# A change to a kernel

A Trainium2 kernel in raw Bass. Each change is traced through the code before it is run; then its result is given, and at the end why.

## The inputs

From the reference program:

~~~python
D_MODEL = 1024
BATCH = 1
SEQ = 256
DEPTH = 2
MEM_TOKENS = 256
GRID_W = 64
A_HEADS = 4
A_HEAD_DIM = D_MODEL // 8
A_WIDTH = A_HEADS * A_HEAD_DIM
A_CONV = 5
A_CHUNK = 128
B_HEADS = 8
B_HEAD_DIM = D_MODEL // 16
B_WIDTH = B_HEADS * B_HEAD_DIM
NA_ROWS = 8
NA_COLS = 16
C_HEADS = 8
C_HEAD_DIM = D_MODEL // 16
C_WIDTH = C_HEADS * 2 * C_HEAD_DIM
Q_BLOCK = 128
X_HEADS = 4
X_HEAD_DIM = D_MODEL // X_HEADS
FFN_HIDDEN = -(-8 * D_MODEL // (3 * 256)) * 256
ROPE_THETA = 10000.0
LN_EPS = 1e-5
DEEPNORM_ALPHA = (2 * DEPTH) ** 0.25
DEEPNORM_BETA = (8 * DEPTH) ** -0.25
N_EVEN = (DEPTH + 1) // 2
N_ODD = DEPTH // 2
EVEN_IN = 4 * A_WIDTH + 4 * A_HEADS + 3 * B_WIDTH
STATE_NEG = -1e30
MEM_LEN = 256
BLOCK_Q = 128
H_A = 8
DH_A = 64
DC_A = 128
H_IDX = 8
DH_IDX = 64
TOPK_MAX = 256
H_SB = 8
DH_SB = 64
C_CONV = 512
CONV_W = 3
W_A = H_A * DH_A
W_SB = H_SB * DH_SB
W_BRANCH = 512
N_BRANCH = 3
H_X = 4
DH_X = 128
D_FF = 2816
N_BUCKETS = 32
MAX_DISTANCE = 128
N_LN = 4
def setup_inputs(seed=0):
    out = dict(first_inputs(seed))
    for name, value in second_inputs(seed + 1).items():
        if name != "x":
            out[name + "_2"] = value
    return out
def setup_inputs(seed=0):
    import zlib
    import numpy as np
    out = dict(_drawn_inputs(seed))
    spreads = {}
    factors = {'even_rpb': 8.0,
     'odd_lambda': 6.864,
     'odd_subln_g': 7.336,
     'b_gate_2': 8.0,
     'kv_norm_g_2': 8.0,
     'rel_bias_2': 8.0}
    for name, (base, spread) in spreads.items():
        noise = np.random.default_rng([zlib.crc32(name.encode()), seed]).standard_normal(out[name].shape)
        drawn = base * np.exp(spread * noise) if base else spread * noise
        out[name] = __import__('jax').numpy.asarray(drawn.astype(out[name].dtype))
    for name, factor in factors.items():
        out[name] = (out[name] * factor).astype(out[name].dtype)
    return out
~~~

## The kernel

This version passes the check below. Parts that the changes do not touch are left out, as marked.

~~~python
from contextlib import ExitStack
import numpy as np
import concourse.bass as bass
from concourse import mybir
F32 = mybir.dt.float32
F32R = mybir.dt.float32r
ALU = mybir.AluOpType
ACT = mybir.ActivationFunctionType
AX = mybir.AxisListType.X
P = 128
D = 1024
KC = D // P
S = 256
TB = S // P
TILE = 2048
RAW, PARTS = 3, 3
FFN = 2816
HC = FFN // P
# ... lines 19 to 27 left out
CONST = {}
# ... lines 29 to 70 left out
def program(nc, ctx, A, out, LAST=14):
    def sb(name, shape, dt=F32, on=None):
        return (on or ctx).enter_context(nc.sbuf_tensor(name, shape, dt))
    def sem(name):
        return ctx.enter_context(nc.semaphore(name))
    x = sb("x", [P, TB, D])
    z = sb("z", [P, TB, D])
    xh = sb("xh", [P, KC, S], F32R)
    xl = sb("xl", [P, KC, S], F32R)
    st = ExitStack()
    btab = sb("btab", [P, 8, 512], F32, st)
    st.close()
    st = ExitStack()
    gs = sb("gs", [P, 8, 512], F32, st)
    st.close()
    oh = sb("oh", [P, KC, S], F32R)
    ol = sb("ol", [P, KC, S], F32R)
    raw = sb("raw", [P, RAW, TILE])
    wh = sb("wh", [P, PARTS, TILE], F32R)
    wl = sb("wl", [P, PARTS, TILE], F32R)
# ... lines 91 to 103 stand in the diff
    st = ExitStack()
    hh = sb("hh", [P, HC, S], F32R, st)
    hl = sb("hl", [P, HC, S], F32R, st)
    gate_s = sb("gate_s", [P, 2, 512], F32, st)
    hid = sb("hid", [P, 2, 512], F32, st)
    st.close()
    st = ExitStack()
# ... lines 111 to 117 left out
    st = ExitStack()
# ... lines 119 to 139 left out
    st = ExitStack()
# ... lines 141 to 143 left out
    st = ExitStack()
# ... lines 145 to 148 left out
    dv = sb("dv", [P, TB, D], F32, st)
# ... lines 150 to 155 left out
    st = ExitStack()
# ... lines 157 to 167 left out
    vs = sb("vs", [P, TB, 512], F32, st)
# ... lines 169 to 184 left out
    rpb_d = nc.dram_tensor("rpb_rows", [64, 8 * 7 * P], F32, kind="Internal").ap()
    bias_d = nc.dram_tensor("bias_rows", [P, 8 * 512], F32, kind="Internal").ap()
    ps = [ctx.enter_context(nc.psum_tensor(f"bank{b}", [P, 512], F32)) for b in range(8)]
    bank_full = [sem(f"bank_full{b}") for b in range(8)]
    bank_free = [sem(f"bank_free{b}") for b in range(8)]
    raw_full = [sem(f"raw_full{r}") for r in range(RAW)]
    out_stored = sem("out_stored")
    named = {}
    def sig(name):
        if name not in named:
# ... lines 195 to 200 stand in the diff
    turn = {"acc": 0, "work": 0}
    halves = {}
    def result(name):
        b, n, _, _ = where[name]
        return ps[b], b, n
    SUB = []
    for layer in range(2):
        for kind in (("even", "odd")[layer], "cross", "ffn"):
            SUB.append((kind, 1, layer, 0))
    for layer in range(2):
        for kind, which in (("ffn", 0), ("merge", 0), ("cross", 0), ("ffn", 1)):
# ... lines 212 to 218 left out
    def ffn_weights(block_no, layer, which):
        if block_no == 1:
            return A["ffn_w_gu"][layer], A["ffn_w_down"][layer]
        return A["ffn_w_in_2"][layer, which], A["ffn_w_out_2"][layer, which]
    def norm_of(j):
        kind, blk, layer, which = SUB[j]
        if blk == 1:
            return A["ln_g"][layer, j % 3], A["ln_b"][layer, j % 3], 1.0
        n = (j - 6) % 4
        return A["ln_g_2"][layer, n], A["ln_b_2"][layer, n], 0.5 if kind == "ffn" else 1.0
    def cross_of(blk, layer):
        if blk == 1:
            return A["mem"][0], A["mem_wq"][layer], A["mem_wkv"][layer], A["mem_wo"][layer], 2
# ... lines 232 to 237 stand in the diff
        b, _, _, freed = where[half_names[n - 1]] if in_banks[n - 1] else (None,) * 4
        if in_banks[n - 1]:
            eng.wait_ge(bank_free[b], freed)
        else:
# ... lines 242 to 244 left out
    def _(pe):
        owed = [0]
        counted = [0]
        def mm(o, a, b, start, stop, full=None, transpose=False):
            ins = pe.transpose(o, a, b) if transpose else pe.matmul(o, a, b, start=start, stop=stop)
            if full is not None:
                bank = where[full][0]
                where[full][2] = min(len(weight_tiles) - 1, counted[0])
                ins.then_inc(bank_full[bank], 1)
            elif owed[0]:
                ins.then_inc(sig("weights_used"), owed[0])
                counted[0] += owed[0]
                owed[0] = 0
        def take(name, ring="work", frees=1):
            b = turn[ring] % 4 + (4 if ring == "work" else 0)
            turn[ring] += 1
            if given[b]:
                pe.wait_ge(bank_free[b], given[b])
            given[b] += frees
            uses[b] += 1
            assert name not in where, name
            where[name] = [b, uses[b], 0, given[b]]
            return ps[b]
# ... lines 268 to 282 stand in the diff
            mm(o, ah, bh, False, last, full)
        def parts(name, in_bank=True):
            halves[name] = len(halves)
            half_names.append(name)
            copies.append((copies[-1] if copies else 0) + (not in_bank))
# ... lines 288 to 305 stand in the diff
                if k0 == 0:
                    for name in names:
                        take(name, ring)
# ... lines 309 to 316 stand in the diff
                        three(o[t][:, 0:width], sh[:, k0 + k, tok], sl[:, k0 + k, tok], h[:, k, :], l[:, k, :],
                              k0 + k == 0, last, names[t] if last else None)
                owed[0] += 1
        def to_T(name, src, ring="work"):
            o = take(name, ring)
            for c in range(4):
                mm(o[:, c * P:c * P + P], src[:, c * P:c * P + P], ident[:, :], True, True,
                   name if c == 3 else None, transpose=True)
        def x_to_T(i, blocks=range(TB)):
            for t in blocks:
                if i == 0:
                    pe.wait_ge(sig("x_loaded"), 16)
                for half in range(2):
                    if i:
                        pe.wait_ge(sig("x_ready"), 4 * (i - 1) + 2 * t + half + 1)
                    to_T(("xT", i, t, half), x[:, t, half * 512:half * 512 + 512])
                    parts(("xT", i, t, half))
        def mem_to_T(j):
            mem_no[0] += 1
            pe.wait_ge(sig("mem_loaded"), 16 * mem_no[0])
            for t in range(TB):
                for half in range(2):
                    to_T(("memT", j, t, half), mem_n[:, t, half * 512:half * 512 + 512])
                    parts(("memT", j, t, half))
        def y_tile(j, W, half, k0, kc):
# ... lines 342 to 347 stand in the diff
            name = ("y", j, t, half)
            o = ps[where[name][0]]
            for k in range(k0, min(k0 + 4, kc)):
                tok = slice(t * P, t * P + P)
                three(o[:, :], sh[:, k, tok], sl[:, k, tok], h[:, k - k0, :], l[:, k - k0, :], k == 0, k == kc - 1,
                      name if k == kc - 1 else None)
        def y_step(j, W, half, k0, kc, sh, sl):
            tile = y_tile(j, W, half, k0, kc)
            for t in range(TB):
                y_products(j, t, half, k0, kc, sh, sl, tile)
            owed[0] += 1
        def out_proj(j, W, kc, sh, sl, need=None, steps=None):
            if steps is None:
                steps = [(half, k0) for half in range(2) for k0 in range(0, kc, 4)]
# ... lines 362 to 369 left out
            tiles = []
            for half, k0 in steps[len(steps) - held:]:
                if need:
                    need(min(k0 + 4, kc))
                tiles.append(y_tile(j, W, half, k0, kc))
                y_products(j, 0, half, k0, kc, sh, sl, tiles[-1])
            for i, (half, k0) in enumerate(steps[len(steps) - held:]):
                if i == held - 1 and j + 1 < LAST:
                    x_to_T(j + 1, [0])
                y_products(j, 1, half, k0, kc, sh, sl, tiles[i])
                owed[0] += 1
# ... lines 381 to 387 stand in the diff
            proj_T(("bgate", l_, n, i), [A["w_mix_in_2"][l_][:, c0:c0 + S]], KC, xh, xl)
        def conv_tile(l_, i):
            what, c0 = (("cc", 3272), ("ch", 3784), ("cb", 2760))[i % 3]
            n = i // 3
            proj_T((what, l_, n), [A["w_mix_in_2"][l_][:, c0 + n * S:c0 + n * S + S]], KC, xh, xl)
            if what == "cb":
                parts(("yc", l_, n), in_bank=False)
# ... lines 395 to 397 left out
        def cross_kv(j):
            _, blk, layer, _ = SUB[j]
            _, _, wkv, _, c = cross_of(blk, layer)
            await_parts()
# ... lines 402 to 417 left out
        def cross(j):
            _, blk, layer, _ = SUB[j]
            _, wq, _, wo, c = cross_of(blk, layer)
            await_parts()
# ... lines 422 to 426 left out
            steps = [(half, k0) for k0 in range(0, 4 * c, 4) for half in range(2)]
            for t in range(4 + 3):
# ... lines 429 to 440 left out
                if c == 2 and t == 5:
                    await_parts(base + 2)
                    y_step(j, wo, *steps[0], 4 * c, oh, ol)
                if t >= 3:
                    u = t - 3
                    await_read(("T", unit[0] + u))
                    o = take(("O", unit[0] + u), "work" if c == 2 and u >= 2 else "acc")
                    for i in range(c):
                        for kb in range(TB):
                            mm(o[:, i * S:i * S + S], xv[:, kb, (c * u + i) * P:(c * u + i + 1) * P],
                               probT[:, u % 2, kb * S:kb * S + S], kb == 0, kb == 1,
                               ("O", unit[0] + u) if i == c - 1 and kb == 1 else None)
                    parts(("O", unit[0] + u))
            unit[0] += 4
            out_proj(j, wo, 4 * c, oh, ol, steps=steps[c - 1:], need=lambda k: await_parts(base + k // c))
        def ffn(j):
# ... lines 457 to 464 stand in the diff
        def even(j):
            W = A["even_w_in"][0]
            await_parts()
            h, l = weights([W[:, 2048:2064]], KC)
            o = take("gates")
            for t in range(TB):
                for k in range(KC):
                    tok = slice(t * P, t * P + P)
                    three(o[:, t * 16:t * 16 + 16], xh[:, k, tok], xl[:, k, tok], h[:, k, :], l[:, k, :],
# ... lines 474 to 569 left out
            for t in range(8 + 3):
# ... lines 571 to 582 left out
                if t in (1, 3):
                    await_parts(mlstm_parts)
                    y_step(j, A["even_w_out"][0], t // 2, 0, KC, oh, ol)
            unit[0] += 8
            await_parts()
            out_proj(j, A["even_w_out"][0], KC, oh, ol, steps=[(0, 4), (1, 4)])
        def heads_out(name, u, v_of, p_of, ring="acc"):
            o = take(name, ring) if u % 2 == 0 else ps[where[name][0]]
            r = slice(64 * (u % 2), 64 * (u % 2) + 64)
            for kb in range(TB):
                mm(o[r, 0:S], v_of(kb), p_of(kb), kb == 0, kb == 1, name if u % 2 and kb == 1 else None)
            if u % 2:
                parts(name)
        def odd(j):
            W = A["odd_w_in"][0]
# ... lines 598 to 604 stand in the diff
                    pe.wait_ge(sig("odd_loaded"), 16)
                o = take(("rot", i), "acc")
                mm(o[:, :], oc[:, 0:P], rs[:, i % 2, :], True, True, ("rot", i))
            def values(half, steps=None):
                proj_N([("dv", t, half) for t in range(TB)], W, 2048 + half * 512, 512, KC, xh, xl, steps,
                       ("work", "acc")[half])
            def normed_to_T(units):
                for u in units:
                    pe.wait_ge(sig("diff_normed"), u + 1)
                    o = take(("OT", u))
                    for tb in range(TB):
                        mm(o[:, tb * P:tb * P + P], on[:, u, tb, :], ident[:, :], True, True,
                           ("OT", u) if tb == 1 else None, transpose=True)
                    parts(("OT", u), in_bank=False)
            rope_tile(0)
            rope_tile(1)
# ... lines 621 to 627 stand in the diff
                    buf = (prob, logit)[u % 2]
                    transposed_probs(u, lambda tb, kb: buf[:, 0, tb * S + kb * P:tb * S + kb * P + P])
                if t + 2 < 8:
                    rotate(t + 2)
                if t < 8:
                    pe.wait_ge(sig("rope_done"), 2 * (t // 2) + 2)
                    for c in range(2):
                        r = slice(64 * c, 64 * c + 64)
                        o = take(("S", unit[0] + t, c))
# ... lines 637 to 643 left out
                if t >= 3:
                    u = t - 3
                    await_read(("T", unit[0] + u), ("dv", 0, u // 4), ("dv", 1, u // 4))
# ... lines 647 to 654 left out
            await_parts()
            y_step(j, wo, 0, 0, KC, oh, ol)
            normed_to_T(range(4, 8))
            y_step(j, wo, 1, 0, KC, oh, ol)
            unit[0] += 8
            await_parts()
            out_proj(j, wo, KC, oh, ol, steps=[(0, 4), (1, 4)])
# ... lines 662 to 668 stand in the diff
                three(o[:, 0:S], h[:, k, 0:P], l[:, k, 0:P], xh[:, k, :], xl[:, k, :], k == 0, k == KC - 1,
                      ("ik", l_) if k == KC - 1 else None)
            o = take(("iw", l_))
            for t in range(TB):
                for k in range(KC):
                    tok = slice(t * P, t * P + P)
                    three(o[:, t * 8:t * 8 + 8], xh[:, k, tok], xl[:, k, tok], h[:, k, P:P + 8], l[:, k, P:P + 8],
                          k == 0, k == KC - 1, ("iw", l_) if t == 1 and k == KC - 1 else None)
            owed[0] += 1
# ... lines 678 to 693 left out
            for n in range(2):
                proj_T(("qs", l_, n), [W[:, 1224 + n * S:1224 + n * S + S]], KC, xh, xl)
            for n in range(2):
                proj_T(("ks", l_, n), [W[:, 1736 + n * S:1736 + n * S + S]], KC, xh, xl)
            await_read(*[(what, l_, n) for what in ("qs", "ks") for n in range(2)])
            pe.wait_ge(sig("merge_loaded"), 32 * (l_ + 1))
            for pair in range(4 + 1):
                for t in range(2 * pair, min(2 * pair + 2, 8)):
                    r = slice(64 * (t % 2), 64 * (t % 2) + 64)
                    o = take(("z", l_, t))
# ... lines 704 to 712 stand in the diff
                        heads_out(("yb", l_, pair - 1), u, lambda kb: vs[:, kb, u * 64:u * 64 + 64],
                                  lambda kb: probT[:, u % 2, kb * S:kb * S + S])
                if pair < 4:
                    filler(l_, 2 * pair)
                    for u in (2 * pair, 2 * pair + 1):
                        pe.wait_ge(sig("softplus_masked"), 8 * l_ + u + 1)
                        o = take(("later", l_, u))
                        sp = prob[:, u % 2, :]
                        mm(o[:, 0:S], tge[:, :], sp[:, 0:S], True, False)
                        mm(o[:, 0:S], ones[:, :], sp[:, S:2 * S], False, True)
# ... lines 723 to 763 left out
            for n in range(4):
                for pos, i in enumerate(BRANCHES):
                    if 3 * n + pos >= 8:
                        gate_tile(l_, 3 * n + pos)
                    if n == 0:
                        await_parts(base if i == 0 else stick_parts)
# ... lines 770 to 772 left out
            await_parts(base + 2)
            y_step(j, wo, 0, 0, KC, oh, ol)
            y_step(j, wo, 1, 0, KC, oh, ol)
            await_parts()
            out_proj(j, wo, KC, oh, ol, steps=[(0, 4), (1, 4)])
        unit = [0]
        mem_no = [0]
        tri_le, tri_ge = ec[:, 0:P], ec[:, P:2 * P]
        pe.wait_ge(sig("ident_loaded"), 16)
        x_to_T(0)
        program_of = {"even": even, "odd": odd, "merge": merge, "cross": cross, "ffn": ffn}
# ... lines 784 to 793 stand in the diff
        tile = [0]
        step = [0]
        high_no = [0]
        unit = [0]
        def split_to(n):
# ... lines 799 to 808 stand in the diff
        def get(name, look=PARTS - 1):
            b, n, _, _ = where[name]
            ahead(name, look)
            act.wait_ge(bank_full[b], n)
            return ps[b]
        def await_read(name):
            act.wait_ge(bank_free[where[name][0]], where[name][3])
        def free(name, ins):
            ins.then_inc(bank_free[where[name][0]], 1)
# ... lines 818 to 821 left out
        def high(name, dst, src):
            assert halves[name] == high_no[0], name
            high_no[0] += 1
            act.activation(dst, src, ACT.Copy).then_inc(sig("part_high"), 1)
        def wait(name, n):
            act.wait_ge(sig(name), n)
        def quad(ap):
            return ap.rearrange("p (c s) -> p c s", c=4)
        def two(ap):
            return ap.rearrange("p (c s) -> p c s", c=2)
        def x_to_T(i, blocks=range(TB)):
            for t in blocks:
                for half in range(2):
                    o = get(("xT", i, t, half), 1 if i == 0 or len(blocks) < TB else PARTS - 1)
                    high(("xT", i, t, half), xh[:, half * 4:half * 4 + 4, t * P:t * P + P], quad(o[:, :]))
# ... lines 837 to 842 stand in the diff
                    x_to_T(j + 1, [t])
        def out_proj(j):
            if cross_after(j):
                for t in range(TB):
                    for half in range(2):
                        name = ("memT", j + 1, t, half)
                        high(name, mh[:, half * 4:half * 4 + 4, t * P:t * P + P], quad(get(name)[:, :]))
            norm(j)
            if cross_after(j):
                c = cross_of(SUB[j + 1][1], 0)[4]
# ... lines 853 to 857 left out
        def exps(g, src, dst, k0=0):
# ... lines 859 to 867 left out
        def softmax(n_units, biased, after, beside=None):
# ... lines 869 to 891 left out
        def cross(j):
# ... lines 893 to 902 left out
            def after(u):
                name = ("O", base + u)
                o = get(name)
                high(name, oh[:, c * u:c * u + c, :], o[:, 0:c * S].rearrange("p (c s) -> p c s", c=c))
            for n in range(c):
                query(n)
# ... lines 909 to 919 stand in the diff
            out_proj(j)
        def even(j):
            for n in range(4):
                o = get(("aqk", n))
                if n == 0:
                    wait("pads_set", 1)
                free(("aqk", n),
                       act.activation(cpad[:, 2 * n:2 * n + 2, 2:2 + S], two(o[:, :]), ACT.Copy))
# ... lines 928 to 946 left out
            act.activation(qkT[:, :, :], qkT[:, :, :], ACT.Silu).then_inc(sig("silu_done"), 1)
# ... lines 948 to 983 left out
        def odd(j):
# ... lines 985 to 993 left out
            def deviations(half):
                wait("diff_var", half + 1)
                v = slice(8 * half, 8 * half + 8)
                act.activation(oss[:, 1, v], oss[:, 0, v], ACT.Sqrt).then_inc(sig("diff_std"), 1)
            def normed(u):
                ahead(("OT", u))
                await_read(("OT", u))
                high(("OT", u), oh[:, u, :], osq[:, u % 2, :])
            def values(half):
                for t in range(TB):
# ... lines 1004 to 1012 stand in the diff
                if t < 8:
                    g = unit[0] + t
                    for c in range(2):
                        src = get(("S", g, c))
                        wait("neg_max", g + 1)
                        free(("S", g, c), exps(g, src, (prob, logit)[t % 2][:, c, :], k0=2 * c))
                if t + 3 < 8:
                    rope_tile(t + 3)
                if t == 6:
                    values(1)
# ... lines 1023 to 1049 left out
        def conv_tile(l_, i):
            n = i // 3
            if i % 3 == 0:
                o = get(("cc", l_, n))
                if n:
                    wait("part_low", copies[halves[("yc", l_, 0)]])
# ... lines 1056 to 1063 left out
        def merge(j):
# ... lines 1065 to 1091 left out
            for pair in range(4 + 1):
                if pair < 4:
                    for u in (0, 1):
                        o = get(("z", l_, 2 * pair + u))
                        if pair and u == 0:
                            wait("stick_probs", 4 * l_ + pair)
# ... lines 1098 to 1105 left out
                if pair < 4:
                    filler(l_, 2 * pair)
                    ahead(("later", l_, 2 * pair + 1))
                    await_read(("later", l_, 2 * pair))
                    await_read(("later", l_, 2 * pair + 1))
# ... lines 1111 to 1145 left out
        for j, (kind, _, _, _) in enumerate(SUB[:LAST]):
            program_of[kind](j)
    @block.vector
    def _(dve):
# ... lines 1150 to 1152 left out
        unit = [0]
        biased_no = [0]
        def split_to(n):
            while tile[0] <= min(n, len(weight_tiles) - 1):
# ... lines 1157 to 1167 stand in the diff
            split_to(where[name][2] + look)
        def get(name, look=PARTS - 1):
            b, n, _, _ = where[name]
            ahead(name, look)
            dve.wait_ge(bank_full[b], n)
            return ps[b]
        def free(name, ins):
            ins.then_inc(bank_free[where[name][0]], 1)
        def await_read(name):
            dve.wait_ge(bank_free[where[name][0]], where[name][3])
        def wait(name, n):
            dve.wait_ge(sig(name), n)
# ... lines 1180 to 1183 left out
        def low(name, dst, src, hi, from_bank=True):
            assert halves[name] == low_no[0], name
            low_no[0] += 1
            wait("part_high", low_no[0])
            assert in_banks[low_no[0] - 1] == from_bank, name
            ins = dve.tensor_tensor(dst, src, hi.bitcast(F32), ALU.subtract)
            if from_bank:
                free(name, ins)
            else:
                ins.then_inc(sig("part_low"), 1)
        def copy_used(name):
            wait("part_low", copies[halves[name]])
        def quad(ap):
            return ap.rearrange("p (c s) -> p c s", c=4)
        def two(ap):
            return ap.rearrange("p (c s) -> p c s", c=2)
        def along(v, n):
            return v.unsqueeze(2).broadcast_to([P, v.shape[1], n])
        def x_to_T(i, blocks=range(TB)):
            for t in blocks:
                for half in range(2):
                    name = ("xT", i, t, half)
                    o = get(name, 1 if i == 0 or len(blocks) < TB else PARTS - 1)
                    c = slice(half * 4, half * 4 + 4)
                    low(name, xl[:, c, t * P:t * P + P], quad(o[:, :]), xh[:, c, t * P:t * P + P])
        def out_proj(j):
            _, _, c = norm_of(j)
# ... lines 1211 to 1216 stand in the diff
                link(dve.bn_stats(stat[:, t, half, :], z[:, t, f]))
            by_block = not cross_after(j) and SUB[j][0] != "ffn"
            if not by_block:
# ... lines 1220 to 1276 left out
                free(("S", g), dve.tensor_tensor(logit[:, g % 2, :], o[:, :], bias_of(g), ALU.add))
# ... lines 1278 to 1291 left out
        def cross(j):
            c = cross_of(SUB[j][1], 0)[4]
            base = unit[0]
            def after(u):
                name = ("O", base + u)
                o = get(name)
                k = slice(c * u, c * u + c)
                low(name, ol[:, k, :], o[:, 0:c * S].rearrange("p (c s) -> p c s", c=c), oh[:, k, :])
            split_to(where[("S", base)][2] + PARTS - 1)
# ... lines 1301 to 1307 stand in the diff
                    await_read(("gate", j, q))
# ... lines 1309 to 1315 stand in the diff
        def even(j):
            o = get("gates")
            wait("even_loaded", 32)
            for t in range(TB):
# ... lines 1320 to 1434 left out
            dve.wait_ge(bank_free[where[("ao", 1)][0]], where[("ao", 1)][3])
# ... lines 1436 to 1449 left out
        def odd(j):
# ... lines 1451 to 1498 left out
            for t in range(8 + 3):
# ... lines 1500 to 1508 left out
                if 1 <= t <= 8:
# ... lines 1510 to 1515 left out
                    for tb in range(TB):
                        sl = slice(tb * S, tb * S + S)
                        ins = dve.tensor_scalar(buf[:, 0, sl], buf[:, 0, sl], rden[:, g % 2, tb:tb + 1], None, ALU.mult)
                    link(ins)
                    for tb in range(TB):
                        sl = slice(tb * S, tb * S + S)
# ... lines 1522 to 1575 left out
        def filler(l_, i):
# ... lines 1577 to 1579 left out
            else:
                ahead(("bgate", l_, number // 3, BRANCHES[number % 3]))
        def merge(j):
            l_ = SUB[j][2]
            for t in range(TB):
                name = ("ckv", l_, t)
# ... lines 1586 to 1591 stand in the diff
            wait("ckv_std", l_ + 1)
            link(dve.reciprocal(cks[:, 0:2], cks[:, 2:4]))
            for t in range(TB):
                dve.tensor_scalar(ckn[:, t, :], ckn[:, t, :], cks[:, t:t + 1], None, ALU.mult)\
# ... lines 1596 to 1606 left out
            for u in range(8):
                split_to(where[("dot", l_, u)][2] + PARTS - 1)
                await_read(("dot", l_, u))
                for tb in range(TB):
                    before = sc_[:, tb * S:tb * S + S] if u == 0 else score[:, tb, :]
# ... lines 1612 to 1626 left out
            for pair in range(4 + 1):
                units = (2 * pair, 2 * pair + 1) if pair < 4 else ()
                for u in units:
                    name = ("z", l_, u)
                    o = get(name)
                    wait("log1p_ready", 4 * l_ + pair + 1)
                    dve.scalar_tensor_tensor(prob[:, u % 2, :], o[:, :], 0.0, logit[:, u % 2, :], ALU.max, ALU.add)\
                       .then_inc(sig("softplus_ready"), 1)
                for u in units:
                    name = ("z", l_, u)
# ... lines 1637 to 1647 stand in the diff
                    low(name, yl[:, 4 + pair - 1, :], o[:, 0:S], yh[:, 4 + pair - 1, :])
                if pair < 4:
                    filler(l_, 2 * pair)
                for u in units:
# ... lines 1652 to 1654 left out
                    free(name, dve.tensor_tensor(logit[:, u % 2, :], logit[:, u % 2, :], o[:, :], ALU.subtract))
                if pair < 4:
# ... lines 1657 to 1706 left out
        for j, (kind, _, _, _) in enumerate(SUB[:LAST]):
            program_of[kind](j)
    @block.gpsimd
    def _(pool):
# ... lines 1711 to 1714 left out
        def await_read(name):
            pool.wait_ge(bank_free[where[name][0]], where[name][3])
# ... lines 1717 to 1720 left out
        def const(dst, name, width, what):
            c0 = CONST[name][0]
            pool.dma_start(dst, A["consts"][:, c0:c0 + width]).then_inc(sig(what), 16)
        def gains(j):
            if j:
                pool.wait_ge(sig("x_ready"), 4 * j)
            g, b, _ = norm_of(j)
# ... lines 1728 to 1737 left out
        def ffn(j):
            pass
        def even(j):
            def load(u):
                for r in range(4):
# ... lines 1743 to 1745 left out
                    c0 = (r // 2) * S
# ... lines 1747 to 1757 left out
            for pair in range(4):
# ... lines 1759 to 1762 left out
                pool.wait_ge(sig("rpb_loaded"), 32 * (pair + 1))
# ... lines 1764 to 1766 left out
                pool.wait_ge(sig("rpb_stored"), 16 * (pair + 1))
# ... lines 1768 to 1781 left out
                load(u)
                if u >= 3:
                    mask(u - 1)
            mask(7)
# ... lines 1786 to 1791 stand in the diff
                .then_inc(sig("lam_loaded"), 16)
# ... lines 1793 to 1798 stand in the diff
                .then_inc(sig("latent_weights"), 16)
            pool.dma_start(uv[:, :, :], A["w_uv_2"][l_].rearrange("h c d -> c h d")).then_inc(sig("latent_weights"), 16)
            pool.memset(zc[:, :, 0:2], 0.0).then_inc(sig("zc_pads"), 1)
            pool.wait_ge(sig("distances_stored"), 16)
# ... lines 1803 to 1813 left out
            pool.wait_ge(sig("part_low"), copies[halves[("yc", l_, 1)]])
            for u in range(8):
# ... lines 1816 to 1818 left out
                for tb in range(TB):
                    c0 = P * (1 - tb)
# ... lines 1821 to 1828 left out
        for name, ap in (("even_conv_w", A["even_conv_w"][0].rearrange("j (c p) -> (j c) p", p=P)),
# ... lines 1830 to 1833 left out
            pool.dma_start(prow[r:r + ap.shape[0], :], ap).then_inc(sig("rows_loaded"), 16)
        const(ec[:, :], "tri_le", 768, "even_loaded")
        pool.dma_start(gbias[:, :], A["even_gate_b"][0].partition_broadcast(P)).then_inc(sig("even_loaded"), 16)
        pool.dma_start(brel0[:, :], A["rel_bias_2"]).then_inc(sig("rel_loaded"), 16)
        const(boneh[:, :], "bucket", 512, "rel_loaded")
        program_of = {"even": even, "odd": odd, "merge": merge, "cross": cross, "ffn": ffn}
        for j, (kind, _, _, _) in enumerate(SUB[:LAST]):
            gains(j)
            program_of[kind](j)
            mem_load(j)
    @block.sync
    def _(sp):
# ... lines 1846 to 1852 stand in the diff
            dst = raw_tile(t).rearrange("p (k c) -> p k c", k=nk)
            c0 = 0
            for piece in pieces:
                c1 = c0 + piece.shape[-1]
                sp.dma_start(dst[:, :, c0:c1], piece.rearrange("(k p) c -> p k c", p=P))\
                  .then_inc(raw_full[t % RAW], 16)
                c0 = c1
# ... lines 1860 to 1876 left out
~~~

## The check

Each version is built for the chip and then run in the instruction-level simulator with its race detector on. The run must end, and the outputs must be finite and agree with the reference within bounds. A version can fail by a data race, a semaphore race, a deadlock, NaN or inf, wrong values, a read of memory that it has not written, or a refusal by the build. The simulator fills memory that was never written with NaN and refuses most reads of bytes that still belong to an earlier tile.

## Change 1, to the kernel above

~~~diff
--- before.py
+++ after.py
@@ -91,13 +91,17 @@
     gb = sb("gb", [P, 2, D])
     ident = sb("ident", [P, P])
     ones = sb("ones", [P, P])
+    st = ExitStack()
+    front_h = sb("front_h", [P, TILE], F32R, st)
+    front_l = sb("front_l", [P, TILE], F32R, st)
+    st.close()
     prob = sb("prob", [P, 2, 512])
     probT = sb("probT", [P, 2, 512])
     logit = sb("logit", [P, 2, 512])
+    bm = sb("bm", [P, 2, 512])
     pc = sb("pc", [P, P])
     stat = sb("stat", [P, TB, 4, 6])
     mv = sb("mv", [P, TB, 4])
-    bm = sb("bm", [P, 2, 512])
     nmax = sb("nmax", [P, 2, 4])
     psum_e = sb("psum_e", [P, 2, 4])
     rden = sb("rden", [P, 2, 4])
@@ -195,6 +199,9 @@
             named[name] = sem(name)
         return named[name]
     weight_tiles = []
+    held_by = {}
+    ring_tiles = [0]
+    entry_first, entry_tiles = {}, {}
     where = {}
     uses = [0] * 8
     given = [0] * 8
@@ -232,6 +239,13 @@
         return A["mem_2"][0], A["xa_wq_2"][layer], A["xa_wkv_2"][layer], A["xa_wo_2"][layer], 1
     def cross_after(j):
         return j + 1 < LAST and SUB[j + 1][0] == "cross"
+    def part_of(n, low):
+        _, nk, w, slot, _ = weight_tiles[n]
+        if slot == "front":
+            return (front_h, front_l)[low][:, 0:nk * w]
+        if slot == "back":
+            return (hh, hl)[low][:, 0:KC, :].rearrange("p k s -> p (k s)")[:, 0:nk * w]
+        return (wh, wl)[low][:, slot, 0:nk * w]
     half_names, copies, in_banks, mem_start = [], [], [], {}
     def await_halves(eng, n):
         eng.wait_ge(sig("part_high"), n)
@@ -268,15 +282,18 @@
         def await_read(*names):
             for name in names:
                 pe.wait_ge(bank_free[where[name][0]], where[name][3])
-        def weights(pieces, nk):
+        def weights(pieces, nk, slot=None):
             n = len(weight_tiles)
             w = sum(piece.shape[-1] for piece in pieces)
-            weight_tiles.append((pieces, nk, w))
+            if slot is None:
+                slot = ring_tiles[0] % PARTS
+                ring_tiles[0] += 1
+            weight_tiles.append((pieces, nk, w, slot, held_by.get(slot)))
+            held_by[slot] = n
             pe.wait_ge(sig("w_high"), n + 1)
             pe.wait_ge(sig("w_low"), n + 1)
-            s = n % PARTS
-            return (wh[:, s, 0:nk * w].rearrange("p (k c) -> p k c", k=nk),
-                    wl[:, s, 0:nk * w].rearrange("p (k c) -> p k c", k=nk))
+            return (part_of(n, 0).rearrange("p (k c) -> p k c", k=nk),
+                    part_of(n, 1).rearrange("p (k c) -> p k c", k=nk))
         def three(o, ah, al, bh, bl, first, last, full=None):
             mm(o, ah, bl, first, False)
             mm(o, al, bh, False, False)
@@ -288,18 +305,16 @@
             in_banks.append(in_bank)
         def await_parts(n=None):
             await_halves(pe, len(halves) if n is None else n)
-        def proj_T(name, pieces, nk, sh, sl, k0=0, ring="work", frees=1, entry=False):
+        def proj_T(name, pieces, nk, sh, sl, k0=0, ring="work", frees=1):
             h, l = weights(pieces, nk)
             o = take(name, ring, frees)
             for m in range(2):
                 for k in range(nk):
-                    if entry and m == 0 and k % 4 == 0:
-                        await_parts(len(halves) - 1 + k // 4)
                     c = slice(m * P, m * P + P)
                     three(o[:, m * S:m * S + S], h[:, k, c], l[:, k, c], sh[:, k0 + k, :], sl[:, k0 + k, :],
                           k == 0, k == nk - 1, name if m == 1 and k == nk - 1 else None)
             owed[0] += 1
-        def proj_N(names, W, c0, width, k_total, sh, sl, steps=None, ring="work", entry=False):
+        def proj_N(names, W, c0, width, k_total, sh, sl, steps=None, ring="work"):
             per = min(TILE // width, k_total)
             for k0 in steps or range(0, k_total, per):
                 nk = min(per, k_total - k0)
@@ -309,8 +324,6 @@
                 o = [ps[where[name][0]] for name in names]
                 h, l = weights([W[k0 * P:(k0 + nk) * P, c0:c0 + width]], nk)
                 for t in range(TB):
-                    if entry:
-                        await_parts(len(halves) - 2 + 2 * t)
                     for k in range(nk):
                         tok = slice(t * P, t * P + P)
                         last = k0 + k == k_total - 1
@@ -342,6 +355,8 @@
             if k0 == 0:
                 for t in range(TB):
                     take(("y", j, t, half), "acc")
+            if SUB[j][0] == "ffn" and half == 1 and k0 == 4:
+                held_by["back"] = len(weight_tiles)
             return weights([W[k0 * P:min(k0 + 4, kc) * P, half * 512:half * 512 + 512]], min(4, kc - k0))
         def y_products(j, t, half, k0, kc, sh, sl, tile):
             h, l = tile
@@ -381,7 +396,51 @@
             if cross_after(j):
                 cross_kv(j + 1)
             elif j + 1 < LAST:
-                x_to_T(j + 1, [1])
+                enter(j + 1)
+        def block_products(name, c0, tile, t, k0, n, first, last, full):
+            h, l = tile
+            o = ps[where[name][0]]
+            tok = slice(t * P, t * P + P)
+            width = h.shape[-1]
+            for k in range(n):
+                three(o[:, c0:c0 + width], xh[:, k0 + k, tok], xl[:, k0 + k, tok], h[:, k, :], l[:, k, :],
+                      first and k == 0, last and k == n - 1, name if full and k == n - 1 else None)
+        def enter(i):
+            kind, blk, layer, which = SUB[i]
+            entry_first[i] = len(weight_tiles)
+            if kind == "ffn":
+                wgu, _ = ffn_weights(blk, layer, which)
+                need = [(wgu[:, 0:S], KC, "front"), (wgu[:, FFN:FFN + S], KC, "back")]
+            elif kind == "odd":
+                w = A["odd_w_in"][0]
+                need = [(w[0:512, 2048:2560], 4, "front"), (w[512:1024, 2048:2560], 4, "back")]
+            else:
+                w = A["w_mix_in_2"][layer]
+                need = [(w[0:512, 2248:2760], 4, "front"), (w[512:1024, 2248:2760], 4, "back"),
+                        (w[:, 512:640], KC, None)]
+            tiles = []
+            for t in range(TB):
+                if t == 1:
+                    x_to_T(i, [1])
+                await_parts()
+                if kind == "ffn":
+                    name = ("gu", i, t)
+                    take(name, "acc", frees=2)
+                else:
+                    name = ("dv", t, 0) if kind == "odd" else ("vs", layer, t)
+                    take(name)
+                for m, (piece, nk, slot) in enumerate(need):
+                    if t == 0:
+                        tiles.append(weights([piece], nk, slot))
+                    if kind == "ffn":
+                        block_products(name, m * S, tiles[m], t, 0, nk, True, True, m == 1)
+                    elif m < 2:
+                        block_products(name, 0, tiles[m], t, 4 * m, nk, m == 0, m == 1, m == 1)
+                    else:
+                        take(("ckv", layer, t))
+                        block_products(("ckv", layer, t), 0, tiles[m], t, 0, nk, True, True, True)
+            entry_tiles[i] = len(need)
+            owed[0] += len(need)
         def gate_tile(l_, k):
             n, i = k // 3, BRANCHES[k % 3]
             c0 = 4296 + 1024 * i + n * S
@@ -457,8 +516,16 @@
             _, blk, layer, which = SUB[j]
             wgu, wdown = ffn_weights(blk, layer, which)
             base = len(halves)
-            for q in range(HC // 2):
-                proj_T(("gate", j, q), [wgu[:, q * S:q * S + S]], KC, xh, xl, entry=q == 0)
+            for q in range(1, HC // 2):
+                proj_T(("gate", j, q), [wgu[:, q * S:q * S + S]], KC, xh, xl)
+                if q == 1:
+                    await_read(("gu", j, 0), ("gu", j, 1))
+                    o = take(("hid", j, 0))
+                    for t in range(TB):
+                        for m in range(2):
+                            mm(o[:, m * S + t * P:m * S + t * P + P], hid[:, t, m * P:m * P + P], ident[:, :],
+                               True, True, ("hid", j, 0) if t == 1 and m == 1 else None, transpose=True)
+                    parts(("hid", j, 0))
                 proj_T(("up", j, q), [wgu[:, FFN + q * S:FFN + q * S + S]], KC, xh, xl)
                 parts(("hid", j, q), in_bank=False)
             out_proj(j, wdown, HC, hh, hl, need=lambda k: await_parts(base + (k + 1) // 2))
@@ -598,7 +665,7 @@
             wo = A["odd_w_out"][0]
             def rope_tile(i):
                 n = ROPE_ORDER[i]
-                proj_T(("rp", i), [W[:, n * S:n * S + S]], KC, xh, xl, entry=i == 0)
+                proj_T(("rp", i), [W[:, n * S:n * S + S]], KC, xh, xl)
             def rotate(i):
                 await_read(("rp", i))
                 if i == 0:
@@ -621,7 +688,6 @@
             rotate(0)
             rope_tile(2)
             rotate(1)
-            values(0)
             for t in range(8 + 3):
                 if 2 <= t < 10:
                     u = t - 2
@@ -662,7 +728,6 @@
         def merge(j):
             _, _, l_, _ = SUB[j]
             W = A["w_mix_in_2"][l_]
-            proj_N([("ckv", l_, t) for t in range(TB)], W, 512, P, KC, xh, xl, entry=True)
             h, l = weights([W[:, 1152:1216], W[:, 1152:1216], W[:, 1216:1224]], KC)
             o = take(("ik", l_))
             for k in range(KC):
@@ -704,9 +769,7 @@
                     for kb in range(TB):
                         mm(o[:, kb * S:kb * S + S], ksT[r, t // 2, kb * P:kb * P + P], qsT[r, t // 2, :], True, True,
                            ("z", l_, t) if kb == 1 else None)
-                if pair == 0:
-                    proj_N([("vs", l_, t) for t in range(TB)], W, 2248, 512, KC, xh, xl)
-                else:
+                if pair:
                     await_read(("vs", l_, 0), ("vs", l_, 1))
                     pe.wait_ge(sig("stick_probs"), 4 * l_ + pair)
                     for u in (2 * pair - 2, 2 * pair - 1):
@@ -784,10 +847,10 @@
         for j, (kind, _, _, _) in enumerate(SUB[:LAST]):
             program_of[kind](j)
     raw_done = []
-    for n, (pieces, _, _) in enumerate(weight_tiles):
+    for n, (pieces, _, _, _, _) in enumerate(weight_tiles):
         raw_done.append(16 * len(pieces) + (raw_done[n - RAW] if n >= RAW else 0))
     def raw_tile(n):
-        _, nk, w = weight_tiles[n]
+        _, nk, w, _, _ = weight_tiles[n]
         return raw[:, n % RAW, 0:nk * w]
     @block.scalar
     def _(act):
@@ -799,10 +862,10 @@
             while tile[0] <= min(n, len(weight_tiles) - 1):
                 t = tile[0]
                 act.wait_ge(raw_full[t % RAW], raw_done[t])
-                if t >= PARTS:
-                    act.wait_ge(sig("weights_used"), t - PARTS + 1)
-                _, nk, w = weight_tiles[t]
-                act.activation(wh[:, t % PARTS, 0:nk * w], raw_tile(t), ACT.Copy).then_inc(sig("w_high"), 1)
+                before = weight_tiles[t][4]
+                if before is not None:
+                    act.wait_ge(sig("weights_used"), before + 1)
+                act.activation(part_of(t, 0), raw_tile(t), ACT.Copy).then_inc(sig("w_high"), 1)
                 tile[0] += 1
         def ahead(name, look=PARTS - 1):
             split_to(where[name][2] + look)
@@ -837,6 +900,8 @@
         def norm(j):
             for t in range(TB):
                 ahead(("y", j, 1 if cross_after(j) else t, 1))
+                if j + 1 in entry_first:
+                    split_to(entry_first[j + 1] + (1 if t == 0 else entry_tiles[j + 1] - 1))
                 wait("var_ready", 2 * j + t + 1)
                 act.activation(mv[:, t, 2:3], mv[:, t, 1:2], ACT.Sqrt).then_inc(sig("std_ready"), 1)
                 if j + 1 < LAST and not cross_after(j):
@@ -909,11 +974,19 @@
             softmax(4, False, after, beside)
             out_proj(j)
         def ffn(j):
-            for q in range(HC // 2 + 1):
+            for t in range(TB):
+                o = get(("gu", j, t))
+                free(("gu", j, t), act.activation(gate_s[:, t, 0:S], o[:, 0:S], ACT.Silu))
+            for q in range(1, HC // 2 + 1):
                 if q < HC // 2:
                     o = get(("gate", j, q))
+                    if q == 1:
+                        await_read(("gu", j, 1))
                     free(("gate", j, q), act.activation(gate_s[:, q % 2, :], o[:, :], ACT.Silu))
-                if q >= 1:
+                if q == 1:
+                    o = get(("hid", j, 0))
+                    high(("hid", j, 0), hh[:, 0:2, :], two(o[:, :]))
+                else:
                     ahead(("up", j, q - 1))
                     await_read(("up", j, q - 1))
                     high(("hid", j, q - 1), hh[:, 2 * q - 2:2 * q, :], two(hid[:, (q - 1) % 2, :]))
@@ -1004,9 +1077,11 @@
                     name = ("dv", t, half)
                     o = get(name)
                     free(name, act.activation(dv[:, t, half * 512:half * 512 + 512], o[:, :], ACT.Copy))
+            ahead(("dv", 0, 0))
+            wait("weights_used", entry_first[j] + 2)
+            values(0)
             for i in range(3):
                 rope_tile(i)
-            values(0)
             for t in range(8 + 2):
                 if t >= 2:
                     probs_T(unit[0] + t - 2)
@@ -1157,11 +1232,10 @@
                 t = tile[0]
                 dve.wait_ge(raw_full[t % RAW], raw_done[t])
                 dve.wait_ge(sig("w_high"), t + 1)
-                if t >= PARTS:
-                    dve.wait_ge(sig("weights_used"), t - PARTS + 1)
-                _, nk, w = weight_tiles[t]
-                dve.tensor_tensor(wl[:, t % PARTS, 0:nk * w], raw_tile(t),
-                                  wh[:, t % PARTS, 0:nk * w].bitcast(F32), ALU.subtract)\
+                before = weight_tiles[t][4]
+                if before is not None:
+                    dve.wait_ge(sig("weights_used"), before + 1)
+                dve.tensor_tensor(part_of(t, 1), raw_tile(t), part_of(t, 0).bitcast(F32), ALU.subtract)\
                    .then_inc(sig("w_low"), 1)
                 tile[0] += 1
         def ahead(name, look=PARTS - 1):
@@ -1211,6 +1285,8 @@
             def residual(t, half):
                 f = slice(half * 512, half * 512 + 512)
                 name = ("y", j, t, half)
+                if half and j + 1 in entry_first:
+                    split_to(entry_first[j + 1] + (1 if t == 0 else entry_tiles[j + 1] - 1))
                 o = get(name, 1 if t and half and not cross_after(j) else PARTS - 1)
                 free(name, dve.scalar_tensor_tensor(z[:, t, f], x[:, t, f], ALPHA / c, o[:, :], ALU.mult, ALU.add))
                 await_read(name)
@@ -1301,7 +1377,14 @@
             softmax(4, False, after)
             out_proj(j)
         def ffn(j):
-            for q in range(HC // 2 + 1):
+            for t in range(TB):
+                name = ("gu", j, t)
+                o = get(name)
+                dve.wait_ge(bank_free[where[name][0]], where[name][3] - 1)
+                free(name, dve.tensor_tensor(hid[:, t, 0:S], gate_s[:, t, 0:S], o[:, S:2 * S], ALU.mult))
+            o = get(("hid", j, 0))
+            low(("hid", j, 0), hl[:, 0:2, :], two(o[:, :]), hh[:, 0:2, :])
+            for q in range(1, HC // 2 + 1):
                 if q < HC // 2:
                     name = ("up", j, q)
                     o = get(name)
@@ -1309,7 +1392,7 @@
                     if q >= 2:
                         copy_used(("hid", j, q - 2))
                     free(name, dve.tensor_tensor(hid[:, q % 2, :], gate_s[:, q % 2, :], o[:, :], ALU.mult))
-                if q >= 1:
+                if q >= 2:
                     k = slice(2 * q - 2, 2 * q)
                     low(("hid", j, q - 1), hl[:, k, :], two(hid[:, (q - 1) % 2, :]), hh[:, k, :], False)
             out_proj(j)
@@ -1586,6 +1669,10 @@
                 o = get(name)
                 free(name, dve.tensor_copy(ckn[:, t, :], o[:, 0:P]))
                 await_read(name)
+            for t in range(TB):
+                name = ("vs", l_, t)
+                o = get(name)
+                free(name, dve.tensor_copy(vs[:, t, :], o[:, :]))
             link(dve.tensor_tensor(cksq[:, :, :], ckn[:, :, :], ckn[:, :, :], ALU.mult))
             link(dve.tensor_reduce(cks[:, 0:2], cksq[:, :, :], AX, ALU.add))
             dve.tensor_scalar(cks[:, 0:2], cks[:, 0:2], 1.0 / P, EPS, ALU.mult, ALU.add).then_inc(sig("ckv_var"), 1)
@@ -1637,11 +1724,6 @@
                     o = get(name)
                     wait("softplus_ready", 8 * l_ + u + 1)
                     free(name, dve.tensor_tensor(logit[:, u % 2, :], o[:, :], sc_[:, 1024:1536], ALU.add))
-                if pair == 0:
-                    for t in range(TB):
-                        name = ("vs", l_, t)
-                        o = get(name)
-                        free(name, dve.tensor_copy(vs[:, t, :], o[:, :]))
                 if pair:
                     name = ("yb", l_, pair - 1)
                     o = get(name)
@@ -1786,6 +1868,7 @@
             unit[0] += 8
             biased[0] += 8
         def odd(j):
+            pool.wait_ge(sig("weights_used"), entry_first[j] + 2)
             const(oc[:, :], "rot", 640, "odd_loaded")
             pool.dma_start(lamt[:, :, :].rearrange("p a e -> p (a e)"),
                            A["odd_lambda"][0].rearrange("a e -> (a e)").partition_broadcast(P))\
@@ -1793,6 +1876,7 @@
             unit[0] += 8
         def merge(j):
             l_ = SUB[j][2]
+            pool.wait_ge(sig("weights_used"), entry_first[j] + 2)
             const(sc_[:, :], "topk_causal", 1536, "merge_loaded")
             const(tge[:, :], "tri_ge", P, "merge_loaded")
             pool.dma_start(uk[:, :, :], A["w_uk_2"][l_].rearrange("(a b) d c -> (b d) a c", b=2))\
@@ -1846,7 +1930,7 @@
         c0 = CONST["ident"][0]
         sp.dma_start(ident[:, :], A["consts"][:, c0:c0 + P]).then_inc(sig("ident_loaded"), 16)
         sp.dma_start(x[:, :, :], A["x"][0].rearrange("(t p) d -> p t d", p=P)).then_inc(sig("x_loaded"), 16)
-        for t, (pieces, nk, w) in enumerate(weight_tiles):
+        for t, (pieces, nk, w, _, _) in enumerate(weight_tiles):
             if t >= RAW:
                 sp.wait_ge(sig("w_high"), t - RAW + 1)
                 sp.wait_ge(sig("w_low"), t - RAW + 1)
~~~

### Trace

1. Hunks in order.
- Allocation: `front_h`, `front_l` (2048 x 4 B = 8192 B each) are overlaid on the buffers after `ones`; `bm` moves up behind `logit`.
- New tables `held_by`, `ring_tiles`, `entry_first`, `entry_tiles`; `part_of` maps a tile to a ring slot, "front" or "back" (first 8 chunks of `hh`/`hl`).
- PE `weights` takes a slot and records the tile whose use it must await.
- `proj_T` and `proj_N` lose `entry`.
- `y_tile` sets `held_by["back"]` at half 1, k0 4 of an ffn.
- New `block_products` and `enter` run the first products of the next sublayer per token block; `out_proj` calls `enter`.
- PE `ffn`: q = 0 becomes `gu` plus transposes into `("hid", j, 0)`. PE `odd`: `values(0)` removed. PE `merge`: ckv and vs projections removed.
- ScalarE and VectorE: splitting waits use the stored predecessor; entry tiles are split in `norm` and `residual`; `ffn` handles `gu`.
- ScalarE `odd`: `values(0)` moves before the ropes, behind a `weights_used` wait. VectorE `merge`: vs copies move behind the ckv copies.
- Pool `odd` and `merge` wait on `weights_used`; sync unpacks five fields.

2. Overlay size. `prob`, `probT`, `logit`, `bm` are each 2 x 512 x 4 = 4096 B. `front_h` covers `prob` and `probT`, `front_l` covers `logit` and `bm`: 16384 B against 16384 B. `pc` and `stat` are untouched. "back" needs 8 x 256 = 2048 elements, which fits `hh[:, 0:KC, :]`.

3. Is `probT` still being read when the front tile is written? Entries follow only cross or ffn sublayers (j = 2, 3, 5, 6, 7, 9, 10, 11, 13). In a cross, `after(u)` on both ScalarE and VectorE does `o = get(name)` on every `("O", ...)`, a wait for the matmuls that read `probT`. That closes it for the cross; an ffn does not use the four buffers in the printed lines.

4. Is `hh` still read when "back" is written after an ffn? `held_by["back"] = len(weight_tiles)` is set just before `weights` appends tile (1, 4), the last step that reads chunks 4 to 7 (chunks 0 to 3 were read at (1, 0)). The split waits `weights_used` for `before + 1`. Closed, given that the held steps, whose count is on left-out lines, lie at the end.

5. `gu` in the ffn. For t = 0 the bank gets gate in columns 0:256 and up in 256:512, each group starting with `first and k == 0`. The second start clears written bits and not data, as the Trainium skill's PSUM page says, and the first group is finished, so its sums stay. ScalarE frees once; VectorE waits `where[name][3] - 1`, so it reads the bank and `gate_s` after ScalarE. The transposes put `hid[:, t, m*P:...]` at column `m * S + t * P`, which is the layout `two(o)` expects. PE has `await_read(("gu", j, 0), ("gu", j, 1))` before them. The `hid` part order (0 in bank, then 1 and on from copies) agrees in PE, `high` and `low`. `hh[:, 0:2, :]` is overwritten only after `get(("hid", j, 0))`, later than the last read of the back tile. The `gu` accumulators come from the "acc" ring, and they reuse the banks of y half 0, which `residual` frees.

6. When does `weights_used` count entry tiles? Let e = `entry_first[i]`. The only printed increment is in `mm`: `elif owed[0]: ins.then_inc(sig("weights_used"), owed[0])`. It rides on the next matmul without `full`. The last y tile's debt is paid by the first product of `enter`, giving e. `owed[0] += len(need)` comes after both token blocks, so the e + 2 value appears only with the first matmul after `enter`.

7. For `odd` (j = 3), which matmul is that? After `enter(3)`, PE `odd` runs definitions, then `rope_tile(0)`, hence `proj_T`: first `weights`, then `o = take(name, ring, frees)`, then the products. Does that `take` wait? `take` uses `b = turn[ring] % 4 + 4` and `pe.wait_ge(bank_free[b], given[b])`. Work-ring takes from the start of `enter`, with the first at position a:
- `("dv", 0, 0)`: a
- `x_to_T(3, [1])`, two halves: a + 1, a + 2
- `("dv", 1, 0)`: a + 3
- `("rp", 0)`: a + 4, the same bank as `("dv", 0, 0)`

So PE waits for `("dv", 0, 0)` to be freed before any rope matmul.

8. Who frees `("dv", 0, 0)`? Only ScalarE's `values(0)`: `free(name, act.activation(dv[...], ...))`. In the new ScalarE `odd` it stands after `ahead(("dv", 0, 0))` and `wait("weights_used", entry_first[j] + 2)`. The count is e at that moment by step 6. Can anything else raise it to e + 2? The printed `mm`, `take` and `weights` hold no other increment, and `weights` emits waits alone. Could the sum already exceed e? Each tile adds one to `owed` in order, and the ring waits of `before + 1` rely on exactly that count, so no.

9. The cycle: PE waits in `take(("rp", 0))` on a free by ScalarE; ScalarE waits for `weights_used` of e + 2, due on PE's first matmul after that take. Neither can go on. The removed code took the dv banks after three rope tiles, and `values(0)` on ScalarE had no `weights_used` wait, so the old order had no such loop. Pool's wait for e + 2 before loading `oc` joins the stall and does not break it.

10. `merge` (j = 7) in the same light. Work takes: `("vs", l, 0)` a, `("ckv", l, 0)` a + 1, two xT halves a + 2 and a + 3, `("vs", l, 1)` a + 4, the bank of `("vs", l, 0)`. PE waits for vs 0 to be freed. VectorE copies vs 0 only after its ckv loop, which does `get(("ckv", l_, 1))`; that result follows the blocked take. A second cycle, independent of the first, met later.

11. Weighing. The overlays, the split order and the ffn arithmetic hold in the printed lines; some buffers in the shared `hh` region are on left-out lines. The circular wait at the start of `odd` depends on no timing: bank position and counter value are fixed when the program is traced. Ffn j = 2 should run through, and j = 3 should stop with PE and ScalarE waiting on each other. The forecast is a deadlock.

Verdict before the run: it deadlocks (chance of passing: 3 in 100).

### Result

The version deadlocked.

~~~text
DeadlockException: Deadlock detected!
simulate(): machine quiescent with 11 timeline(s) still parked — deadlock:
  Core 0: DVE waits for PL, PL waits for PE, PE waits for ACT, ACT waits for DVE.
  Core 0: DVE is stuck at I-21177 (TensorTensor, kernel.py:1537): lam_loaded (Sem175) is 0 and must be >= 16. PL I-24778 (DMACopy, kernel.py:1873) would add 16, but comes 1 instruction after I-24777, where PL is stuck.
  Core 0: PL is stuck at I-24777 (DMACopy, kernel.py:1805): weights_used (Sem125) is 69 and must be >= 71. PE I-3442 (Matmult, kernel.py:263) would add 2, but comes 1 instruction after I-3441, where PE is stuck; 298 more instructions would add to it.
  Core 0: PE is stuck at I-3441 (EventSemaphore, just before kernel.py:263): bank_free4 (Sem112) is 29 and must be >= 30. ACT I-18247 (Activation, kernel.py:1079) would add 1, but comes 2 instructions after I-18244, where ACT is stuck; 107 more instructions would add to it.
  Core 0: ACT is stuck at I-18244 (Activation, kernel.py:1060): lam_sums (Sem162) is 0 and
~~~

## Trying a fix

Steps 7 to 9 found this: `weights_used` 69 of 71, `bank_free4` 29 of 30. ACT parks earlier, on `lam_sums` (message cut), behind Pool's wait. The repair waits on the last entry product's `bank_full`; for step 10 it moves ckv to "acc" and splits merge tiles sooner.

~~~diff
--- before.py
+++ after.py
@@ -438,5 +438,5 @@
                         block_products(name, 0, tiles[m], t, 4 * m, nk, m == 0, m == 1, m == 1)
                     else:
-                        take(("ckv", layer, t))
+                        take(("ckv", layer, t), "acc")
                         block_products(("ckv", layer, t), 0, tiles[m], t, 0, nk, True, True, True)
             entry_tiles[i] = len(need)
@@ -902,5 +902,5 @@
                 ahead(("y", j, 1 if cross_after(j) else t, 1))
                 if j + 1 in entry_first:
-                    split_to(entry_first[j + 1] + (1 if t == 0 else entry_tiles[j + 1] - 1))
+                    split_to(entry_first[j + 1] + entry_tiles[j + 1] - 1 + t)
                 wait("var_ready", 2 * j + t + 1)
                 act.activation(mv[:, t, 2:3], mv[:, t, 1:2], ACT.Sqrt).then_inc(sig("std_ready"), 1)
@@ -1078,6 +1078,5 @@
                     o = get(name)
                     free(name, act.activation(dv[:, t, half * 512:half * 512 + 512], o[:, :], ACT.Copy))
-            ahead(("dv", 0, 0))
-            wait("weights_used", entry_first[j] + 2)
+            get(("dv", 1, 0))
             values(0)
             for i in range(3):
@@ -1665,4 +1664,5 @@
         def merge(j):
             l_ = SUB[j][2]
+            get(("ckv", l_, 1), PARTS)
             for t in range(TB):
                 name = ("ckv", l_, t)
@@ -1869,5 +1869,5 @@
             biased[0] += 8
         def odd(j):
-            pool.wait_ge(sig("weights_used"), entry_first[j] + 2)
+            pool.wait_ge(bank_full[where[("dv", 1, 0)][0]], where[("dv", 1, 0)][1])
             const(oc[:, :], "rot", 640, "odd_loaded")
             pool.dma_start(lamt[:, :, :].rearrange("p a e -> p (a e)"),
@@ -1877,5 +1877,5 @@
         def merge(j):
             l_ = SUB[j][2]
-            pool.wait_ge(sig("weights_used"), entry_first[j] + 2)
+            pool.wait_ge(bank_full[where[("ckv", l_, 1)][0]], where[("ckv", l_, 1)][1])
             const(sc_[:, :], "topk_causal", 1536, "merge_loaded")
             const(tge[:, :], "tri_ge", P, "merge_loaded")
~~~

The result of `("dv", 1, 0)` follows every front and back product and precedes the blocked take, so Pool can load, ACT can free the bank and PE can go on. In merge, vs 0 and vs 1 no longer share a bank. ACT splits the third tile before `var_ready`, so VectorE's second residual finds it. The main risk is a data race or a wait on left-out merge lines, which this deadlock would have hidden. Chance of passing: 66 in 100.

The patched version passed the check.

The pass bears out the cause: with the waits on `bank_full` the ring is gone, though no chip ran it. The patch cures the fault and keeps the early entry products. `get(("ckv", l_, 1), PARTS)` gives up copying ckv 0 while the second block is still being multiplied. That wait and the earlier split guess at left-out lines; no run tested either alone, nor the "acc" move.

## Why change 1 failed

The rule comes from the code: `mm` pays `weights_used` on a later matmul without `full`, so a wait on it may stand only where PE reaches that matmul without anything that the waiter, or an engine that depends on the waiter, does only after that wait. Here Pool's wait held back the load of `lamt` on which VectorE stood, VectorE held back the `lam_sums` on which ScalarE stood, and ScalarE held back the free that PE's `take` needed. Before the change Pool's load of `lamt` had no such wait. An increment on the last product itself also protects the overlay: TensorE matmuls complete in order, per the Trainium skill.

A chip would hang too: its engines wait on the same semaphores.

The trace in hindsight. The forecast of a deadlock was right. Steps 6 to 8 decided it: the owed count and the fifth work-ring take.

Step 9 is false in one place: "ScalarE waits for `weights_used` of e + 2". ScalarE was stuck earlier, on `lam_sums`. The step also says Pool's wait "joins the stall"; it is a link of the reported ring. Step 11's "PE and ScalarE waiting on each other" is false for the same reason. The shorter ring was latent, not run.

Step 10's `merge` ring follows from printed lines and was never reached by the failing run; the patched version lacks it, since `ckv` moves to "acc" and `vs` 1 no longer takes the bank of `vs` 0.

Steps 3 and 4 rested partly on left-out lines. Step 11's "split order" was not traced for the third entry tile of `merge`: whether ScalarE splits it in time for VectorE's second residual turns on left-out lines between `residual` and `var_ready`.

To carry over. When a change makes an engine wait on a deferred counter such as `weights_used`, find the exact instruction that pays it. Then check whether any wait before that instruction, such as that of a bank `take`, needs something that the waiting engine, or one that depends on it, does only after its own wait.
